# A change to a kernel

A Trainium2 kernel in raw Bass. Each change is traced through the code before it is run; then its result is given, and at the end why.

## The inputs

From the reference program:

~~~python
D_MODEL = 1024
BATCH = 1
SEQ = 512
DEPTH = 2
GRID_W = 64
CTX_LEN = 256
EPS = 1e-6
ADA_CHUNKS = 6
MLA_HEADS = 4
MLA_NOPE = 64
MLA_ROPE = 32
MLA_QK = MLA_NOPE + MLA_ROPE
MLA_V = 64
MLA_Q_LORA = 192
MLA_KV_LORA = 128
ROPE_THETA = 10000.0
Q_BLOCK = 128
GDN_HEADS = 4
GDN_DK = 128
GDN_DV = 128
GDN_CONV = 3
GDN_CHUNK = 64
POOL_WINDOWS = (2, 4, 8, 16)
POOL_GROUP = 64
POOL_WIDTH = POOL_GROUP * len(POOL_WINDOWS)
D_MIX = MLA_HEADS * MLA_V + GDN_HEADS * GDN_DV + POOL_WIDTH
N_EXPERTS = 16
EC_CAPACITY_FACTOR = 2
D_EXPERT = 512
IN_SPLITS = (MLA_Q_LORA, MLA_KV_LORA, MLA_ROPE,
             GDN_HEADS * GDN_DK, GDN_HEADS * GDN_DK, GDN_HEADS * GDN_DV, GDN_HEADS * GDN_DV,
             2 * GDN_HEADS, 2 * GDN_HEADS, POOL_WIDTH)
IN_COLS = sum(IN_SPLITS)
kernel_name = "hybrid_mla_gdn_pool_ecmoe_dit"
~~~

The reference program's inputs, by name, type and shape:

~~~text
x: float32 [1, 512, 1024]
c: float32 [1, 1024]
ctx: float32 [1, 256, 1024]
c_ctx: float32 [1024]
ada_w: float32 [2, 1024, 6144]
ada_b: float32 [2, 6144]
norm1_g: float32 [2, 1024]
norm2_g: float32 [2, 1024]
w_in: float32 [2, 1024, 2672]
mla_q_a_norm: float32 [2, 192]
mla_w_uq: float32 [2, 192, 384]
mla_kv_a_norm: float32 [2, 128]
mla_w_ukv: float32 [2, 128, 512]
mla_q_norm: float32 [2, 96]
mla_k_norm: float32 [2, 96]
gdn_conv_w: float32 [2, 3, 1536]
gdn_a_log: float32 [2, 2, 4]
gdn_dt_bias: float32 [2, 2, 4]
gdn_norm_g: float32 [2, 128]
pool_w: float32 [2, 4, 64, 64]
pool_scale: float32 [2, 256]
w_out: float32 [2, 1024, 1024]
moe_router: float32 [2, 1024, 16]
moe_w_gate: float32 [2, 16, 1024, 512]
moe_w_up: float32 [2, 16, 1024, 512]
moe_w_down: float32 [2, 16, 512, 1024]
~~~

## The kernel

This version passes the check below. Parts that the changes do not touch are left out, as marked.

~~~python
from contextlib import ExitStack
import numpy as np
import concourse.bass as bass
from concourse import mybir
F32 = mybir.dt.float32
ALU = mybir.AluOpType
ACT = mybir.ActivationFunctionType
AX = mybir.AxisListType
P = 128
D = 1024
KD = D // P
CTX = 256
# ... lines 13 to 15 left out
CT = CTX // P
DEPTH = 2
# ... lines 18 to 22 left out
QK = NOPE + ROPE
Q_LORA, KV_LORA = 192, 128
GH = 4
# ... lines 26 to 31 left out
CAP_L = 2 * SEQ // N_EXP
CAP_C = 2 * CTX // N_EXP
# ... lines 34 to 36 left out
LEVELS = 7
HALF = P // 2
LENT = 4
FIRST_CHUNK = 8
SPARE = (2, 3)
# ... lines 42 to 57 left out
SLOTS = 6
# ... lines 59 to 61 left out
SLOT_COLS = 256
BANKS = 8
# ... lines 64 to 70 left out
def shape_constants():
# ... lines 72 to 74 left out
    lev = np.zeros((P, 2, LEVELS, HALF), np.float32)
    half = HALF * (s // HALF)[:, None] + np.arange(HALF)[None, :]
    for n in range(LEVELS - 1):
        b = 1 << n
        same = (s[:, None] // (2 * b)) == (half // (2 * b))
# ... lines 80 to 106 left out
def build_program(nc, A, out):
    ctx = ExitStack()
    with ctx:
        def sb(name, shape):
            return ctx.enter_context(nc.sbuf_tensor(name, shape, F32))
        def sem(name):
            return ctx.enter_context(nc.semaphore(name))
        xT = sb("xT", [P, KD, T])
        hT = sb("hT", [P, KD, T])
        ring = sb("ring", [P, SLOTS, KD * SLOT_COLS])
        big = sb("big", [P, 12 * T])
        sz = sb("sz", [P, 4 * T])
        dT = sb("dT", [P, 2, T])
# ... lines 120 to 123 left out
        lev = sb("lev", [P, 2, LEVELS, HALF])
# ... lines 125 to 143 left out
        psum = ctx.enter_context(nc.psum_tensor("psum", [P, BANKS, 512], F32))
# ... lines 145 to 147 left out
        def at(t, first, shape):
            n = int(np.prod(shape))
            v = t[:, first:first + n]
            if len(shape) == 2:
                return v.rearrange("p (a b) -> p a b", a=shape[0])
            if len(shape) == 3:
                return v.rearrange("p (a b c) -> p a b c", a=shape[0], b=shape[1])
            if len(shape) == 4:
                return v.rearrange("p (a b c d) -> p a b c d", a=shape[0], b=shape[1], c=shape[2])
            return v
# ... lines 158 to 172 left out
        rtrow = dT[0:N_EXP, :, :].rearrange("p c t -> p (c t)")[:, 2 * SLOT_COLS:2 * SLOT_COLS + T]
# ... lines 174 to 181 left out
        KT = at(arena, 0, (H, T))
        QT = at(arena, 4 * T, (H, T))
# ... lines 184 to 186 left out
        PRs = [[PR, at(ring[:, LENT + l, :], 0, (T,))] for l in range(DEPTH)]
        PTs = [[PT, at(ring[:, LENT + l, :], T, (NT, P))] for l in range(DEPTH)]
        G1 = GH * P
        S = at(arena, 0, (2, GH, P))
        gQG = [[at(arena, (2 + 2 * q + d) * G1, (GH, P)) for d in range(2)] for q in range(2)]
        gE = [[at(arena, (6 + 2 * q + d) * G1, (GH, P)) for d in range(2)] for q in range(2)]
        gEB = [at(arena, (10 + d) * G1, (GH, P)) for d in range(2)]
        gE0 = [[at(ring[:, SPARE[l], :], d * G1, (GH, P)) for d in range(2)] for l in range(DEPTH)]
        gEB0 = [[at(ring[:, SPARE[l], :], (2 + d) * G1, (GH, P)) for d in range(2)] for l in range(DEPTH)]
        gV = [at(arena, (12 + d) * G1, (GH, P)) for d in range(2)]
        gK = [at(arena, (14 + d) * G1, (GH, P)) for d in range(2)]
# ... lines 198 to 209 stand in the diff
        eye = lev[:, 0, LEVELS - 1, :]
        szT = at(sz, 0, (4, T))
        arow = dT[:, :, :].rearrange("p c t -> p (c t)")[:, 0:2 * SLOT_COLS].rearrange("p (a c) -> p a c", a=2)
        hrow = at(big, 0, (NT, D))
        n_slot = KD * SLOT_COLS
# ... lines 215 to 217 left out
        places = [at(big, NT * D, (KD, SLOT_COLS)), xT[:, :, 0:CTX], at(sz, 0, (2, D)), at(arena, 7 * T, (2, D)),
                  at(big, CT * D, (2, D)), at(big, CT * D + n_slot, (2, D))]
        assert CTX == SLOT_COLS and NT * D + n_slot <= 12 * T
# ... lines 221 to 224 left out
        tkw = dT[0:CTX_ROW + N_EXP, :, :].rearrange("p c t -> p (c t)")[:, 2 * SLOT_COLS:2 * SLOT_COLS + SEQ]
# ... lines 226 to 259 left out
        slot_full = [sem("slot_full%d" % i) for i in range(SLOTS)]
# ... lines 261 to 280 left out
        where = {}
        uses = [0] * BANKS
# ... lines 283 to 299 left out
        def product_ready(eng, key, i=None):
            b, n, per = where[key]
            eng.wait_ge(bank_full[b], plus(n + 1, per, i))
            return psum[:, b, :]
        def read_out(ins, key):
            ins.then_inc(bank_free[where[key][0]], 1)
        def evacuated(eng, key, i=None):
            b, n, per = where[key]
            eng.wait_ge(bank_free[b], plus(n + 1, per, i))
# ... lines 309 to 314 left out
        def row_jobs(l):
            first = CT if l else 0
# ... lines 317 to 335 left out
        def channel_parameters(eng, l):
            for dst, src in (
# ... lines 338 to 347 left out
                eng.dma_start(dst, src).then_inc(sems[l]["pcol"], 16)
        block = ctx.enter_context(nc.Block())
        @block.tensor
        def _(pe):
            held = []
            def claim(key):
                while turn[0] % BANKS in held:
                    turn[0] += 1
                b = turn[0] % BANKS
                turn[0] += 1
                if uses[b]:
                    pe.wait_ge(bank_free[b], uses[b])
                where[key] = (b, uses[b], 0)
                uses[b] += 1
                return psum[:, b, :]
            def done(ins, key):
                ins.then_inc(bank_full[where[key][0]], 1)
# ... lines 365 to 377 left out
            def stay_warm(n):
# ... lines 379 to 382 left out
                if uses[b]:
                    pe.wait_ge(bank_free[b], uses[b])
# ... lines 385 to 442 left out
            for l in range(DEPTH):
# ... lines 444 to 463 left out
                def chunk(key, w, c0, c1, which):
                    bs = [(g, claim(key + (g,))) for g in which]
# ... lines 466 to 521 left out
                def project(n):
                    kind, i = jobs[n]
# ... lines 524 to 532 left out
                def turn_rows(n):
                    kind, i = jobs[n]
# ... lines 535 to 562 left out
                def gate_steps():
                    for m in range(4):
                        if m % 2 == 0:
                            w = weights(("in", l, 9 + m // 2))
                        bs = [(g, ("in", l, "z%d" % m, g)) for g in segs]
                        bs = [(g, key, claim(key)) for g, key in bs]
# ... lines 569 to 598 left out
                def weighted(n):
                    i, h = calls[n]
                    nk = sum(keys_of(i))
                    if h == 0:
                        claim(("o", l, i))
                        held.append(where[("o", l, i)][0])
                    b = psum[:, where[("o", l, i)][0], :]
# ... lines 606 to 612 left out
                    else:
                        done(m, ("o", l, i))
                        held.remove(where[("o", l, i)][0])
                def turn_attention(n):
                    i, h = calls[n]
                    if h == H - 1:
                        key = ("at", l, i)
                        b = claim(key)
                        evacuated(pe, ("o", l, i))
# ... lines 622 to 629 stand in the diff
                        m = f(b[:, h * P:(h + 1) * P], h)
                    done(m, key)
                def gdn_piece(what, j, d):
# ... lines 633 to 635 left out
                    if what == "g" and j == 0:
                        heads(("g", l, j, d), lambda o, h: pe.matmul(
                            o, lhsT=gb[:, 0, i, d * GH + h:d * GH + h + 1].to_broadcast([P, P]), rhs=tri[:, d, :],
                            start=True, stop=True))
                    elif what == "kk":
                        heads(("kk", l, j, d), lambda o, h: pe.matmul(
                            o, lhsT=qkvT[:, GH + h, t], rhs=qkvT[:, GH + h, t], start=True, stop=True))
                    elif what == "qk" and use_o:
                        heads(("qk", l, j, d), lambda o, h: pe.matmul(
                            o, lhsT=qkvT[:, GH + h, t], rhs=qkvT[:, h, t], start=True, stop=True))
                    elif what == "kv":
# ... lines 647 to 650 left out
                    elif what == "wt":
                        evacuated(pe, ("kr", l, j, d))
                        pe.wait_ge(s["xd"], j + 1)
                        evacuated(pe, ("u6", l, j))
                        heads(("wt", l, j, d), lambda o, h: pe.matmul(
                            o, lhsT=gK[d][:, h, :], rhs=gX[:, d, h, :], start=True, stop=True))
                    elif what == "v":
# ... lines 658 to 662 left out
                        for h in range(GH):
                            o = b[:, h * P:(h + 1) * P]
                            m = pe.matmul(o, lhsT=gX[:, d, h, :], rhs=gV[d][:, h, :], start=True, stop=j == 0)
                            if j:
                                m = pe.matmul(o, lhsT=gK[d][:, h, :], rhs=S[:, d, h, :], start=False, stop=True)
                        done(m, ("v", l, j, d))
                    elif what == "go" and use_o:
                        b = claim(("go", l, j, d))
# ... lines 671 to 679 left out
                        done(m, ("go", l, j, d))
                    elif what == "st" and j < NT - 1:
# ... lines 682 to 684 left out
                def gdn_between(j, slot):
# ... lines 686 to 688 left out
                        gdn_piece("qk", 0, slot - 1)
                    if l == 0:
# ... lines 691 to 707 stand in the diff
                        pe.wait_ge(s["gbd"], 1)
                        for d in range(2):
                            m = pe.matmul(b[:, d * NT * GH:(d + 1) * NT * GH], lhsT=tri[:, d, :],
                                          rhs=gb[:, 0, :, d * GH:(d + 1) * GH], start=True, stop=True)
                        done(m, ("gc", l))
# ... lines 713 to 717 left out
                    if n == 3:
                        evacuated(pe, ("gc", l))
                        b = claim(("gt", l))
                        done(pe.transpose(b[0:2 * NT * GH, 0:P], gc.rearrange("p d i h -> p (d i h)"), ident[:, :]),
# ... lines 722 to 726 left out
                for n, (i, h) in enumerate(calls):
# ... lines 728 to 734 left out
                    for part, nk in enumerate(keys_of(i)):
# ... lines 736 to 740 left out
                        done(m, key)
# ... lines 742 to 748 left out
                for c in range(2):
                    for g in segs:
                        key = ("pm", l, c, g)
                        b = claim(key)
                        pe.wait_ge(s["pool"], c + 1)
                        t0, n = SEGS[g]
                        done(pe.matmul(b[:, 0:n], lhsT=poolw[:, c, :], rhs=dT[:, c, t0:t0 + n], start=True,
# ... lines 756 to 758 left out
                lent_prior[l] = last_in[LENT + 1 - l]
                spare_prior[l] = last_in[SPARE[l]]
                for j in range(NT):
                    x = gXC[j % 2]
                    if j:
                        diagonal_blocks(j)
# ... lines 765 to 818 stand in the diff
                for what in ("wt", "v", "go"):
                    for d in range(2):
                        gdn_piece(what, NT - 1, d)
                def head_squares(h):
                    pe.wait_ge(s["osq"], h + 1)
                    for g in segs:
                        t0, n = SEGS[g]
                        key = ("on", l, h, g)
                        b = claim(key)
                        done(pe.matmul(b[:, 0:n], lhsT=ones[:, :], rhs=sqb[:, h % 2, t0:t0 + n], start=True,
                                       stop=True), key)
                out_w, out_b = {}, {}
                def out_part(n, ks):
                    if n // 2 not in out_w:
                        out_w[n // 2] = weights(("out", l, n // 2))
                    if n not in out_b:
                        out_b[n] = [(g, claim(("y", l, n, g))) for g in segs]
                        held.extend(where[("y", l, n, g)][0] for g in segs)
# ... lines 837 to 863 left out
                bs = [(g, claim(("rtT", l, g))) for g in segs]
# ... lines 865 to 915 left out
                def pair(claim_, done_, weights_, free_, here, i, nxt):
# ... lines 917 to 958 left out
                    def down(q, ys):
# ... lines 960 to 970 left out
                        if need_ctx:
                            for f in range(2):
                                for c in range(2):
                                    for e in range(2):
                                        r = (2 * c + e) * CAP_C
                                        h0 = 2 * P + (2 * e + f) * CAP_C
# ... lines 977 to 1072 left out
                with pe.Fori(0, PAIRS - 1) as i:
# ... lines 1074 to 1077 left out
                    def done2(ins, name):
                        ins.then_inc(bank_full[where[("moe", l, name)][0]], 1)
                    def weights2(n, k):
# ... lines 1081 to 1084 left out
                        pe.wait_ge(slot_full[slot_of[m]], i * (16 * ringed // SLOTS) + 16 * (nth_in[m] + 1))
# ... lines 1086 to 1123 left out
        def _(sp):
# ... lines 1125 to 1147 left out
            def part_of_pair(n, l, first, part):
# ... lines 1149 to 1155 left out
                if part < SLOTS:
                    sp.dma_start(slot(n, KD // 2, 2 * SLOT_COLS), src).then_inc(slot_full[slot_of[n]], 16)
                else:
                    dst = places[part - SLOTS]
                    if part == SLOTS:
                        dst = at(big, NT * D, (KD // 2, 2 * SLOT_COLS))
                    if part == SLOTS + 1:
                        src = src.rearrange("p k (j c) -> p (k j) c", j=2)
                    sp.dma_start(dst, src).then_inc(place_full[(part - SLOTS) // 2], 16)
            def expert(n, l, e, m):
                if m < 4:
# ... lines 1167 to 1169 left out
                    dst = slot(n, KD, SLOT_COLS)
                else:
                    src = A["moe_w_down"][l, e].rearrange("(k p) d -> p k d", p=P)[:, 2 * (m - 4):2 * (m - 4) + 2, :]
                    dst = slot(n, 2, D)
                sp.dma_start(dst, src).then_inc(slot_full[slot_of[n]], 16)
# ... lines 1175 to 1193 left out
            for l in range(DEPTH):
                while loads[n][0] in ("ada", "in", "out"):
                    kind, m, g = loads[n]
                    if kind == "in":
                        columns(n, A["w_in"][m], *IN_LOADS[g][1:])
                        if IN_LOADS[g][0] == "kvr":
                            c0 = IN_LOADS[g][2] - IN_LOADS[g][1]
                            dst = ring[:, slot_of[n], :].rearrange("p (k c) -> p k c", k=KD)[:, :, c0:c0 + 16]
                            src = A["w_in"][m].rearrange("(k p) c -> p k c", p=P)[:, :, OFF[7]:OFF[9]]
                            sp.dma_start(dst, src).then_inc(sems[l]["abw"], 16)
# ... lines 1204 to 1259 left out
        def _(act):
# ... lines 1261 to 1272 left out
            def inverse_roots(l, dst, keys, bias, scale):
# ... lines 1274 to 1280 left out
                act.activation(dst[:, t0:T], dst[:, t0:T], ACT.Exp, scale=-0.5).then_inc(sems[l]["rinv"], 1)
# ... lines 1282 to 1331 left out
            for dst, name in ((tri[:, :, :], "k_tri"), (rope[:, :, :, :], "k_rope"),
                              (poolc[:, :, :], "k_pool"), (lev[:, :, :, :], "k_lev")):
                act.dma_start(dst, A[name]).then_inc(s_const, 16)
            for l in range(DEPTH):
# ... lines 1336 to 1378 left out
                def turned(n):
                    kind, i = jobs[n]
                    key = (kind + "t", l, i)
                    b = product_ready(act, key)
                    dst = (KT if kind == "k" else QT)[0:QK, :, i * P:(i + 1) * P]
# ... lines 1384 to 1438 left out
                def turned_att(i):
                    b = product_ready(act, ("at", l, i))
                    read_out(act.copy(QT[:, 0:2, i * P:(i + 1) * P],
                                      b[:, 0:2 * P].rearrange("p (c t) -> p c t", c=2)), ("at", l, i))
                def gate_out(m):
                    for g in segs:
                        t0, w = SEGS[g]
# ... lines 1446 to 1452 stand in the diff
                        if j:
                            act.wait_ge(s["xg"], 2 * (j - 1) + d + 1)
# ... lines 1455 to 1464 left out
                    elif what == "wt":
                        b = product_ready(act, ("wt", l, j, d))
                        read_out(act.mul(gK[d].rearrange("p h c -> p (h c)"), b, -1.0), ("wt", l, j, d))
                def decay_rows(j, d):
                    if j >= 2 and (need_ctx or tile_of(d, j - 2) >= CT):
                        product_ready(act, ("go", l, j - 2, d))
                    elif j >= 2:
# ... lines 1472 to 1504 left out
                for n, (i, h) in enumerate(calls):
# ... lines 1506 to 1527 left out
                    if len(parts) == 2:
# ... lines 1529 to 1532 left out
                        read_out(act.copy(PTs[l][n % 2][:, 4:6, :].rearrange("p j c -> p (j c)"), b[:, 0:2 * P]), key)
# ... lines 1534 to 1537 left out
                act.copy(mixT[:, 0:2, t_first:T], QT[:, 0:2, t_first:T]).then_inc(s["att"], 1)
# ... lines 1539 to 1544 left out
                    decay_rows(1, d)
                for j in range(NT):
                    gdn_between(j, 0)
# ... lines 1548 to 1561 stand in the diff
                    gdn_piece("wt", NT - 1, d)
                for d in range(2):
# ... lines 1564 to 1608 left out
                def pair(here, i, nxt):
# ... lines 1610 to 1644 left out
        def _(dve):
            chain = [0, 0]
            def link(ins, l):
                chain[l] += 1
                ins.then_inc(sems[l]["dve"], 1)
                dve.wait_ge(sems[l]["dve"], chain[l])
# ... lines 1651 to 1688 left out
            for l in range(DEPTH):
# ... lines 1690 to 1754 left out
                def scale_rows(n):
                    kind, i = jobs[n]
# ... lines 1757 to 1822 left out
                def row_max(n):
# ... lines 1824 to 1829 left out
                    for part, nk in enumerate(parts):
                        b = product_ready(dve, ("s", l, i, h, part))
                        link(dve.reduce_max(mx[:, n % 2, part:part + 1], b[:, 0:nk * P], AX.X), l)
# ... lines 1833 to 1835 left out
                def attention_out(n):
# ... lines 1837 to 1839 left out
                    if i >= CT:
                        link(dve.tensor_tensor(rden, sm[:, i % 2, :, 0], sm[:, i % 2, :, 1], ALU.add), l)
                    else:
                        link(dve.tensor_copy(rden, sm[:, i % 2, :, 0]), l)
                    link(dve.reciprocal(rden, rden), l)
                    b = product_ready(dve, ("o", l, i))
                    for c in range(2):
                        m = dve.tensor_tensor(
                            att_of(i)[:, c, :].rearrange("p (h c) -> p h c", h=2),
                            b[:, c * P:(c + 1) * P].rearrange("p (h c) -> p h c", h=2),
                            rden[:, 2 * c:2 * c + 2].unsqueeze(2).to_broadcast([P, 2, DV]), ALU.mult)
# ... lines 1851 to 1857 stand in the diff
                    use_o = need_ctx or i >= CT
                    key = (what, l, j, d)
                    if what == "g":
# ... lines 1861 to 1867 left out
                        if j == 0:
                            dve.tensor_tensor(gt4[:, 0, d, 0, :], b[:, :, end], g1, ALU.subtract)
                            read_out(dve.tensor_tensor(gE0[l][d], b, g1.unsqueeze(2).to_broadcast([P, GH, P]),
                                                       ALU.subtract), key)
                            return
                        dve.tensor_tensor(gE[j % 2][d], b, g1.unsqueeze(2).to_broadcast([P, GH, P]), ALU.subtract)
                        if j >= 2:
                            evacuated(dve, ("st", l, j - 2, d))
                        dve.tensor_tensor(gt4[:, j % 2, d, 0, :], b[:, :, end], g1, ALU.subtract)
                        dve.tensor_copy(gt4[:, j % 2, d, 1, :], b[:, :, end]).then_inc(s["xg"], 1)
                    elif what == "kk":
                        b = product_ready(dve, key).rearrange("p (h c) -> p h c", h=GH)
# ... lines 1880 to 1892 stand in the diff
                        x = gE[j % 2][d].rearrange("p h c -> p (h c)")
                        read_out(dve.tensor_tensor(x, b, x, ALU.mult), key)
                    elif what == "kv":
# ... lines 1896 to 1898 left out
                        dve.tensor_tensor(gK[d], b, bg[:, d, i, :].unsqueeze(2).to_broadcast([P, GH, P]), ALU.mult)
                        read_out(dve.tensor_tensor(gKD[d], b, gt4[:, j % 2, d, 0, :].unsqueeze(2).to_broadcast(
# ... lines 1901 to 1904 left out
                        read_out(dve.tensor_tensor(gV[d], b, be.unsqueeze(2).to_broadcast([P, GH, P]), ALU.mult), key)
                    elif what == "v":
                        b = product_ready(dve, key)
                        read_out(dve.tensor_copy(gV[d].rearrange("p h c -> p (h c)"), b), key)
                    elif what == "go" and use_o:
                        b = product_ready(dve, key).rearrange("p (h c) -> p h c", h=GH)
                        o = mixT[:, 2:2 + GH, i * P:(i + 1) * P]
                        first = [tile_of(1 - d, x) for x in range(NT)].index(i) > j
                        if first:
# ... lines 1914 to 1916 left out
                    elif what == "st" and j < NT - 1:
# ... lines 1918 to 1926 left out
                def gdn_between(j, slot):
                    for what, i, d in between(j, slot):
                        gdn_piece(what, i, d)
# ... lines 1930 to 1941 stand in the diff
                        read_out(dve.tensor_copy(gc.rearrange("p d i h -> p (d i h)"), b[:, 0:2 * NT * GH]), ("gc", l))
                    if n == 1:
# ... lines 1944 to 1948 left out
                    if n == 2:
                        dve.wait_ge(s["egc"], 1)
                        for d in range(2):
                            link(dve.tensor_tensor(bg[:, d, :, :], bg[:, d, :, :], gb[:, 1, :, d * GH:(d + 1) * GH],
# ... lines 1953 to 1961 left out
                for n, (i, h) in enumerate(calls):
# ... lines 1963 to 1984 left out
                for j in range(NT):
                    if j:
                        inverse_of_blocks(j)
# ... lines 1988 to 1996 stand in the diff
                    key = ("u6", l, j)
                    b = product_ready(dve, key)[:, 0:GH * HALF].rearrange("p (h c) -> p h c", h=GH)
                    for d in range(2):
                        r, c = rows_of[d], rows_of[1 - d]
                        m = dve.tensor_copy(gX[r, d, :, c], b[r, :, :])
                    read_out(m, key)
                    gdn_between(j, 2 * LEVELS - 2)
# ... lines 2004 to 2009 left out
                for h in range(GH):
# ... lines 2011 to 2013 left out
                    link(dve.tensor_tensor(o, o, r, ALU.mult), l)
# ... lines 2015 to 2085 left out
                def pair(here, i, nxt):
# ... lines 2087 to 2090 left out
                    dve.tensor_copy(gnow.unsqueeze(1), now).then_inc(s["cur"], 1)
# ... lines 2092 to 2144 left out
        def _(pool):
            chain = [0, 0]
            def link(ins, l):
                chain[l] += 1
                ins.then_inc(sems[l]["pool_e"], 1)
                pool.wait_ge(sems[l]["pool_e"], chain[l])
# ... lines 2151 to 2158 left out
            def parameters(l):
                s = sems[l]
                for dst, src in (
# ... lines 2162 to 2174 left out
                    pool.dma_start(dst, src).then_inc(s["par"], 16)
            for l in range(DEPTH):
# ... lines 2177 to 2192 left out
                for c in range(2):
# ... lines 2194 to 2207 left out
                    for g in segs:
# ... lines 2209 to 2217 left out
                        else:
                            link(m, l)
                if l == 0:
                    pool.wait_ge(s["zrow"], 1)
                    pool.dma_start(accD.rearrange("(i p) d -> p i d", p=P),
                                   zeros.unsqueeze(1).to_broadcast([P, SEQ // P, D])).then_inc(s["scat"], 16)
                pool.wait_ge(s["par"], 16 * PAR_DMAS)
                jobs, units = row_jobs(l)
                for n, (kind, i) in enumerate(jobs):
                    pool.wait_ge(s["rowa"], n + 1)
                    r = rows[:, n % 2, :, :]
                    w = rown[:, 0 if kind == "k" else 1, :].unsqueeze(1).to_broadcast([P, H, QK])
                    m = pool.tensor_tensor(r, r, w, ALU.mult)
                    if i >= CT:
                        link(m, l)
                        x = r[:, :, NOPE:QK]
                        link(pool.tensor_tensor(rot1, x, rope[:, i - CT, 0, :].unsqueeze(1).to_broadcast(
# ... lines 2235 to 2237 left out
                        for a in range(2):
                            link(pool.tensor_tensor(rot2[:, :, :, a, :], x4[:, :, :, 1 - a, :],
                                                    s4[:, :, a, :].unsqueeze(1).to_broadcast([P, H, 2, ROPE // 4]),
                                                    ALU.mult), l)
                        m = pool.tensor_tensor(x, rot1, rot2.rearrange("p h g a e -> p h (g a e)"), ALU.add)
                    m.then_inc(s["row2"], 1)
# ... lines 2244 to 2250 stand in the diff
                    for d in range(2):
                        pool.wait_ge(s["dex"], 2 * j + d + 1)
# ... lines 2253 to 2255 left out
                        pool.tensor_tensor(gEB[d] if j else gEB0[l][d], gE[j % 2][d] if j else gE0[l][d],
                                           gb[:, 1, i, d * GH:(d + 1) * GH].unsqueeze(2)
                                           .to_broadcast([P, GH, P]), ALU.mult).then_inc(s["eb"], 1)
                    if j:
                        one_sided(j)
                def one_sided(j):
                    for d in range(2):
                        if need_ctx or tile_of(d, j) >= CT:
                            pool.wait_ge(s["eb"], 2 * j + d + 1)
                            pool.tensor_tensor(gE[j % 2][d], gE[j % 2][d] if j else gE0[l][d],
# ... lines 2266 to 2290 stand in the diff
                    for d in range(2):
                        i = tile_of(d, j)
# ... lines 2293 to 2300 left out
                pool.wait_ge(s["ml"], 3)
                if l == 0:
                    pool.wait_ge(s["dm"], 2)
                for d in range(2):
                    link(pool.memset(gX[rows_of[1 - d], d, :, rows_of[d]], 0.0), l)
                for j in range(NT):
# ... lines 2307 to 2318 stand in the diff
                    if j + 1 < NT:
# ... lines 2320 to 2328 stand in the diff
                        queries(j + 1)
                product_ready(pool, ("rt", l))
# ... lines 2331 to 2344 left out
                for p in range(PAIRS):
                    if p == 1:
                        product_ready(pool, ("first", l, "x3"))
                    elif p:
                        product_ready(pool, ("moe", l, "x3"), p - 2)
                    for g in reversed(segs):
                        dst, n = (xlat, 2 * CAP_L) if g else (xctx, 2 * CAP_C)
# ... lines 2352 to 2393 left out
~~~

## The check

Each version is built for the chip and then run in the instruction-level simulator with its race detector on. The run must end, and the outputs must be finite and agree with the reference within bounds. A version can fail by a data race, a semaphore race, a deadlock, NaN or inf, wrong values, a read of memory that it has not written, or a refusal by the build. The simulator fills memory that was never written with NaN and refuses most reads of bytes that still belong to an earlier tile.

## Change 1, to the kernel above

~~~diff
--- before.py
+++ after.py
@@ -198,12 +198,15 @@
         gKD = [at(arena, (16 + d) * G1, (GH, P)) for d in range(2)]
         def lent_views(l):
             with_p, other = ring[:, LENT + l, :], ring[:, LENT + 1 - l, :]
-            xc = [at(t, c * G1, (2, 2, GH * HALF)).rearrange("p d x (h c) -> p d x h c", h=GH)
-                  for t, c in ((other, 0), (with_p, 2))]
-            return (at(with_p, 0, (2, GH, P)), xc, at(other, 2 * G1, (2, GH, HALF)),
-                    [at(other, 3 * G1 + q * GH * HALF, (GH, HALF)) for q in range(2)],
-                    at(with_p, 3 * G1, (2, GH, HALF)))
-        gAS = at(dT[:, :, :].rearrange("p c t -> p (c t)"), 2 * SLOT_COLS, (2, GH, HALF))
+            xc = [at(t, c * G1, (2, 2 * GH, HALF)) for t, c in ((other, 0), (with_p, 2))]
+            return (at(with_p, 0, (2, GH, P)), xc, [at(other, 2 * G1 + q * GH * HALF, (GH, HALF)) for q in range(2)])
+        XB, XTB = (1, 2, 3, 4), (6, 7, 0, 5)
+        gA0 = ring[:, LENT:SLOTS, 3 * G1:4 * G1].rearrange("p d (s c) -> p d s c", s=2 * GH)
+        gA = at(dT[:, :, :].rearrange("p c t -> p (c t)"), 2 * SLOT_COLS, (2, 2 * GH, HALF))
+        def x_half(h, n):
+            return n % 2 if h == 3 else 0
+        def xt_half(h, n):
+            return n % 2 if h == 3 else 1 if h < 2 else 0
         gML = [at(mlaw, q * G1, (2, GH, HALF)) for q in range(2)]
         gW = at(wbuf, 0, (2, GH, HALF))
         gZ = at(wbuf, 0, (GH, HALF))
@@ -622,8 +625,13 @@
                         for c in range(2):
                             m = pe.transpose(b[:, c * P:(c + 1) * P], att_of(i)[:, c, :], ident[:, :])
                         done(m, key)
-                gX, gXC, gAC, gAO, _ = lent_views(l)
+                gX, gXC, gAO = lent_views(l)
                 j_out = 0 if need_ctx else CT
+                def claim_more(key, first):
+                    b = where[first][0]
+                    where[key] = (b, uses[b], 0)
+                    uses[b] += 1
+                    return psum[:, b, :]
                 def heads(key, f, wait=None):
                     b = claim(key)
                     for h in range(GH):
@@ -691,17 +699,61 @@
                         if slot < 2 * ADA_CHUNK:
                             ada_load(slot % 2)
                 rows_of = [slice(r * HALF, (r + 1) * HALF) for r in range(2)]
-                across = [(rows_of[r], rows_of[1 - r]) for r in range(2)]
                 def diagonal_blocks(j):
                     pe.wait_ge(s["ml"], (LEVELS - 1) * j + 1)
+                    keys = ("t0o", l, j), ("t0d", l, j)
+                    bs = [claim(key) for key in keys]
                     for d in range(2):
-                        key = ("t0", l, j, d)
-                        b = claim(key)
-                        for h in range(GH):
-                            for r, o in across:
-                                m = pe.matmul(b[o, h * HALF:(h + 1) * HALF], lhsT=gML[0][r, d, h, :], rhs=eye[r, :],
-                                              start=True, stop=True)
-                        done(m, key)
+                        for i in range(2):
+                            for kind, h in enumerate((i, 2 + i)):
+                                c = (2 * d + i) * HALF
+                                for k in range(2):
+                                    r, o = rows_of[k ^ x_half(h, 1)], rows_of[k ^ xt_half(h, 1)]
+                                    m = pe.matmul(bs[kind][o, c:c + HALF], lhsT=gML[0][r, d, h, :], rhs=eye[r, :],
+                                                  start=True, stop=True)
+                                if (d, i) == (1, 1):
+                                    done(m, keys[kind])
+                def level_factor(j, n, x):
+                    bs = [None, None]
+                    for d in range(2):
+                        keys = ("zo", l, j, d, n), ("zd", l, j, d, n)
+                        for kind in range(2):
+                            if d == 0:
+                                bs[kind] = claim(keys[kind])
+                            else:
+                                claim_more(keys[kind], ("zd" if kind else "zo", l, j, 0, n))
+                        if n > 1:
+                            evacuated(pe, ("xb", l, j, d, n - 1))
+                        elif d == 0:
+                            evacuated(pe, ("t0o", l, j))
+                            evacuated(pe, ("t0d", l, j))
+                        for i, pair in enumerate(((0, 3), (1, 2))):
+                            if i and n > 1:
+                                evacuated(pe, ("x", l, j, d, n - 1))
+                            for kind, h in enumerate(pair):
+                                c = (2 * d + h % 2) * HALF
+                                for k in range(2):
+                                    t, o = rows_of[k ^ xt_half(h, n)], rows_of[k ^ x_half(h, n)]
+                                    m = pe.matmul(bs[kind][o, c:c + HALF], lhsT=gML[n % 2][t, d, h, :],
+                                                  rhs=x[t, d, XTB[h], :], start=True, stop=True)
+                                if i:
+                                    done(m, keys[kind])
+                def level_update(j, n, x, d):
+                    keys = ("x", l, j, d, n), ("xb", l, j, d, n)
+                    bs = [claim(key) for key in keys]
+                    for kind in range(2):
+                        evacuated(pe, ("zd" if kind else "zo", l, j, d, n))
+                    same, other = ((2, 1), (0, 0), (1, 0), (2, 0)), ((3, 0), (3, 1), (0, 1), (1, 1))
+                    for i in range(GH):
+                        for kind, (h, transposed) in enumerate((same[i], other[i])):
+                            for k in range(2):
+                                a = rows_of[k ^ x_half(h, n)]
+                                o = rows_of[k ^ (xt_half(h, n + 1) if transposed else x_half(h, n + 1))]
+                                w, v = gW[a, d, h, :], x[a, d, XB[h], :]
+                                m = pe.matmul(bs[kind][o, i * HALF:(i + 1) * HALF], lhsT=v if transposed else w,
+                                              rhs=w if transposed else v, start=True, stop=True)
+                            if i == GH - 1:
+                                done(m, keys[kind])
                 def first_chunk(n):
                     if n == 0:
                         b = claim(("gc", l))
@@ -765,54 +817,35 @@
                     gdn_between(j, 0)
                     for n in range(1, LEVELS - 1):
                         pe.wait_ge(s["ml"], (LEVELS - 1) * j + n + 1)
-                        for d in range(2):
-                            key = ("z", l, j, d, n)
-                            b = claim(key)
-                            evacuated(pe, ("xb", l, j, d, n - 1) if n > 1 else ("t0", l, j, d))
-                            for h in range(GH):
-                                for r, o in across:
-                                    m = pe.matmul(b[r, h * HALF:(h + 1) * HALF], lhsT=gML[n % 2][o, d, h, :],
-                                                  rhs=x[o, d, 1, h, :], start=True, stop=True)
-                            done(m, key)
+                        level_factor(j, n, x)
                         gdn_between(j, 2 * n - 1)
                         if n == 1:
                             pe.wait_ge(s["x0"], j + 1)
                         for d in range(2):
-                            key, other = ("x", l, j, d, n), ("xb", l, j, d, n)
-                            b = claim(key)
-                            b2 = claim(other)
-                            if n > 1:
-                                evacuated(pe, ("x", l, j, d, n - 1))
-                            evacuated(pe, ("z", l, j, d, n))
-                            for h in range(GH):
-                                for r in rows_of:
-                                    m = pe.matmul(b[r, h * HALF:(h + 1) * HALF], lhsT=gW[r, d, h, :],
-                                                  rhs=x[r, d, 0, h, :], start=True, stop=True)
-                                for r, o in across:
-                                    m2 = pe.matmul(b2[o, h * HALF:(h + 1) * HALF], lhsT=x[r, d, 0, h, :],
-                                                   rhs=gW[r, d, h, :], start=True, stop=True)
-                            done(m, key)
-                            done(m2, other)
+                            level_update(j, n, x, d)
                         gdn_between(j, 2 * n)
-                    key = ("z6", l, j)
-                    b = claim(key)
+                    keys = ("z6d", l, j), ("z6o", l, j)
+                    bs = [claim(key) for key in keys]
                     for d in range(2):
                         evacuated(pe, ("xb", l, j, d, LEVELS - 2))
-                    for h in range(GH):
-                        for d in range(2):
-                            m = pe.matmul(b[rows_of[d], h * HALF:(h + 1) * HALF], lhsT=gAO[j % 2][rows_of[d], h, :],
-                                          rhs=x[rows_of[d], d, 1, h, :], start=True, stop=True)
-                    done(m, key)
+                        evacuated(pe, ("x", l, j, d, LEVELS - 2))
+                    for i in range(2):
+                        for kind, h in enumerate((i, 2 + i)):
+                            for d in range(2):
+                                t = rows_of[1 - d ^ xt_half(h, LEVELS - 1)]
+                                m = pe.matmul(bs[kind][rows_of[d], i * HALF:(i + 1) * HALF], lhsT=gAO[j % 2][t, h, :],
+                                              rhs=x[t, d, XTB[h], :], start=True, stop=True)
+                            if i:
+                                done(m, keys[kind])
                     gdn_between(j, 2 * LEVELS - 3)
                     key = ("u6", l, j)
                     b = claim(key)
-                    evacuated(pe, ("z6", l, j))
-                    for d in range(2):
-                        evacuated(pe, ("x", l, j, d, LEVELS - 2))
+                    evacuated(pe, ("z6d", l, j))
+                    evacuated(pe, ("z6o", l, j))
                     for h in range(GH):
                         for d in range(2):
                             r = rows_of[d]
-                            m = pe.matmul(b[r, h * HALF:(h + 1) * HALF], lhsT=x[r, d, 0, h, :], rhs=gZ[r, h, :],
+                            m = pe.matmul(b[r, h * HALF:(h + 1) * HALF], lhsT=x[r, d, XB[h], :], rhs=gZ[r, h, :],
                                           start=True, stop=True)
                     done(m, key)
                     gdn_between(j, 2 * LEVELS - 2)
@@ -1446,7 +1479,7 @@
                         key = ("in", l, "z%d" % m, g)
                         b = product_ready(act, key)
                         read_out(act.copy(szT[:, m, t0:t0 + w], b[:, 0:w]), key)
-                gX, gXC, gAC, gAO, _ = lent_views(l)
+                gX, gXC, gAO = lent_views(l)
                 def gdn_piece(what, j, d):
                     if what == "g":
                         e = gE[j % 2][d] if j else gE0[l][d]
@@ -1548,14 +1581,15 @@
                     for n in range(1, LEVELS - 1):
                         gdn_between(j, 2 * n - 1)
                         for d in range(2):
-                            for w, name in ((1, "xb"), (0, "x")):
+                            for w, name in ((GH, "xb"), (0, "x")):
                                 key = (name, l, j, d, n)
                                 b = product_ready(act, key)[:, 0:GH * HALF]
-                                read_out(act.copy(gXC[j % 2][:, d, w, :, :].rearrange("p h c -> p (h c)"), b), key)
+                                read_out(act.copy(gXC[j % 2][:, d, w:w + GH, :].rearrange("p h c -> p (h c)"), b), key)
                         gdn_between(j, 2 * n)
-                    key = ("z6", l, j)
-                    b = product_ready(act, key)
-                    read_out(act.mul(gZ.rearrange("p h c -> p (h c)"), b[:, 0:GH * HALF], -1.0), key)
+                    for w, name in ((0, "z6d"), (2, "z6o")):
+                        key = (name, l, j)
+                        b = product_ready(act, key)[:, 0:2 * HALF]
+                        read_out(act.mul(gZ[:, w:w + 2, :].rearrange("p h c -> p (h c)"), b, -1.0), key)
                     gdn_between(j, 2 * LEVELS - 3)
                     gdn_between(j, 2 * LEVELS - 2)
                 for d in range(2):
@@ -1851,7 +1885,7 @@
                     read_out(m, ("o", l, i))
                 dve.wait_ge(s_const, 16 * CONST_DMAS)
                 dve.wait_ge(s_sum, 16)
-                gX, gXC, gAC, gAO, gAS0 = lent_views(l)
+                gX, gXC, gAO = lent_views(l)
                 rows_of = [slice(r * HALF, (r + 1) * HALF) for r in range(2)]
                 def gdn_piece(what, j, d):
                     i = tile_of(d, j)
@@ -1880,13 +1914,14 @@
                         dve.wait_ge(s["eb"], 2 * j + d + 1)
                         if j:
                             dve.wait_ge(s["ml"], (LEVELS - 1) * j)
-                        across, decay = (gAS, gEB[d]) if j else (gAS0, gEB0[l][d])
+                        a, decay = (gA, gEB[d]) if j else (gA0, gEB0[l][d])
                         for r in range(2):
                             c = slice(r * HALF, (r + 1) * HALF)
-                            dve.tensor_tensor(gAC[c, d, :, :], b[c, :, c], decay[c, :, c], ALU.mult)
-                            dve.tensor_tensor(across[rows_of[1 - r], d, :, :], b[c, :, c], decay[c, :, c], ALU.mult)
+                            dve.tensor_tensor(a[c, d, 0:GH, :], b[c, :, c], decay[c, :, c], ALU.mult)
+                            dve.tensor_tensor(a[rows_of[1 - r], d, GH:2 * GH, :], b[c, :, c], decay[c, :, c], ALU.mult)
                         c, r = rows_of[d], rows_of[1 - d]
-                        read_out(dve.tensor_tensor(gAO[j % 2][c, :, :], b[r, :, c], decay[r, :, c], ALU.mult), key)
+                        dve.tensor_tensor(gAO[j % 2][c, 0:2, :], b[r, 0:2, c], decay[r, 0:2, c], ALU.mult)
+                        read_out(dve.tensor_tensor(gAO[j % 2][r, 2:4, :], b[r, 2:4, c], decay[r, 2:4, c], ALU.mult), key)
                     elif what == "qk" and use_o:
                         b = product_ready(dve, key)
                         dve.wait_ge(s["dm"], 2 * (j - j_out) + d + 1)
@@ -1930,12 +1965,14 @@
                     if j == 0 and slot in (1, 2):
                         gdn_piece("qk", 0, slot - 1)
                 j_out = 0 if need_ctx else CT
-                eyes = eye.unsqueeze(1).to_broadcast([P, GH, HALF])
+                eyes = eye.unsqueeze(1).unsqueeze(1).to_broadcast([P, 2, 2, HALF])
+                eyes2 = eye.unsqueeze(1).to_broadcast([P, 2, HALF])
                 def inverse_of_blocks(j):
-                    for d in range(2):
-                        key = ("t0", l, j, d)
-                        b = product_ready(dve, key)[:, 0:GH * HALF].rearrange("p (h c) -> p h c", h=GH)
-                        read_out(dve.tensor_tensor(gXC[j % 2][:, d, 1, :, :], eyes, b, ALU.subtract), key)
+                    x = gXC[j % 2]
+                    for name, dst in (("t0o", x[:, :, XTB[0]:XTB[1] + 1, :]), ("t0d", x[:, :, XTB[2]:XTB[3] + 1:5, :])):
+                        key = (name, l, j)
+                        b = product_ready(dve, key)[:, 0:GH * HALF].rearrange("p (d h c) -> p d h c", d=2, h=2)
+                        read_out(dve.tensor_tensor(dst, eyes, b, ALU.subtract), key)
                 def first_chunk(n):
                     if n == 0:
                         b = product_ready(dve, ("gc", l))
@@ -1988,9 +2025,11 @@
                     gdn_between(j, 0)
                     for n in range(1, LEVELS - 1):
                         for d in range(2):
-                            key = ("z", l, j, d, n)
-                            b = product_ready(dve, key)[:, 0:GH * HALF].rearrange("p (h c) -> p h c", h=GH)
-                            read_out(dve.tensor_tensor(gW[:, d, :, :], eyes, b, ALU.subtract), key)
+                            for h0, name in ((0, "zo"), (2, "zd")):
+                                key = (name, l, j, d, n)
+                                b = product_ready(dve, key)[:, 2 * d * HALF:2 * (d + 1) * HALF]
+                                read_out(dve.tensor_tensor(gW[:, d, h0:h0 + 2, :], eyes2,
+                                                           b.rearrange("p (h c) -> p h c", h=2), ALU.subtract), key)
                         gdn_between(j, 2 * n - 1)
                         gdn_between(j, 2 * n)
                     gdn_between(j, 2 * LEVELS - 3)
@@ -2244,7 +2283,7 @@
                 pool.wait_ge(s["gbd"], 1)
                 pool.wait_ge(s["lmul"], 2 * GH)
                 product_ready(pool, ("gc", l))
-                gX, gXC, gAC, gAO, gAS0 = lent_views(l)
+                gX, gXC, gAO = lent_views(l)
                 rows_of = [slice(r * HALF, (r + 1) * HALF) for r in range(2)]
                 j_out = 0 if need_ctx else CT
                 def decays(j):
@@ -2266,25 +2305,32 @@
                                                tri[:, d, :].unsqueeze(1).to_broadcast([P, GH, P]), ALU.mult
                                                ).then_inc(s["dm"], 1)
                 def masked(n, j):
-                    pool.tensor_tensor(gML[n % 2], gAC if n == 0 else gAS if j else gAS0, lev[:, :, n, :].unsqueeze(2).to_broadcast([P, 2, GH, HALF]),
-                                       ALU.mult).then_inc(s["ml"], 1)
+                    a = gA if j else gA0
+                    first = a[:, :, 0:2, :] if n == 0 else a[:, :, GH:GH + 2, :]
+                    second = a[:, :, 2:8:5, :] if n == 0 or n % 2 else a[:, :, 2:4, :]
+                    mask = lev[:, :, n, :].unsqueeze(2).to_broadcast([P, 2, 2, HALF])
+                    pool.tensor_tensor(gML[n % 2][:, :, 0:2, :], first, mask, ALU.mult)
+                    pool.tensor_tensor(gML[n % 2][:, :, 2:4, :], second, mask, ALU.mult).then_inc(s["ml"], 1)
+                def mask_read(j, n):
+                    product_ready(pool, ("zo", l, j, 1, n))
+                    product_ready(pool, ("zd", l, j, 1, n))
                 def begin(j):
                     for d in range(2):
                         evacuated(pool, ("kk", l, j, d))
                     if j:
-                        product_ready(pool, ("z", l, j - 1, 1, 4))
+                        mask_read(j - 1, 4)
                     masked(0, j)
                     pool.wait_ge(s["ml"], (LEVELS - 1) * j + 1)
                     if j >= 2:
                         product_ready(pool, ("u6", l, j - 2))
-                    pool.tensor_tensor(gXC[j % 2][:, :, 0, :, :], eye.unsqueeze(1).unsqueeze(1).to_broadcast(
+                    pool.tensor_tensor(gXC[j % 2][:, :, XB[0]:XB[0] + GH, :], eye.unsqueeze(1).unsqueeze(1).to_broadcast(
                         [P, 2, GH, HALF]), gML[0], ALU.subtract).then_inc(s["x0"], 1)
                     if j:
-                        product_ready(pool, ("z", l, j - 1, 1, 5))
+                        mask_read(j - 1, 5)
                     masked(1, j)
                 def third_mask(j):
-                    for d in range(2):
-                        product_ready(pool, ("t0", l, j, d))
+                    product_ready(pool, ("t0o", l, j))
+                    product_ready(pool, ("t0d", l, j))
                     pool.wait_ge(s["x0"], j + 1)
                     masked(2, j)
                 def queries(j):
@@ -2307,12 +2353,13 @@
                     if j:
                         third_mask(j)
                     for n in range(3, LEVELS - 1):
-                        product_ready(pool, ("z", l, j, 1, n - 2))
+                        mask_read(j, n - 2)
                         masked(n, j)
                     if j + 1 < NT:
                         decays(j + 1)
                     for d in range(2):
                         evacuated(pool, ("xb", l, j, d, LEVELS - 2))
+                        evacuated(pool, ("x", l, j, d, LEVELS - 2))
                         if j:
                             product_ready(pool, ("v", l, j - 1, d))
                     pool.wait_ge(s["ml"], (LEVELS - 1) * (j + 1))
@@ -2320,9 +2367,15 @@
                         pool.wait_ge(s["eb"], 2 * j + 4)
                         if j + 1 >= j_out:
                             pool.wait_ge(s["dm"], 2 * (j + 1 - j_out) + 2)
-                    link(pool.tensor_copy(gX[rows_of[0], :, :, rows_of[0]], gXC[j % 2][rows_of[1], :, 1, :, :]), l)
-                    pool.tensor_copy(gX[rows_of[1], :, :, rows_of[1]], gXC[j % 2][rows_of[0], :, 1, :, :]
-                                     ).then_inc(s["xd"], 1)
+                    x = gXC[j % 2]
+                    for k in range(2):
+                        r, o = rows_of[k], rows_of[1 - k]
+                        link(pool.tensor_copy(gX[r, :, 0:2, r], x[o, :, XTB[0]:XTB[1] + 1, :]), l)
+                        m = pool.tensor_copy(gX[r, :, 2:4, r], x[r, :, XTB[2]:XTB[3] + 1:5, :])
+                        if k == 0:
+                            link(m, l)
+                        else:
+                            m.then_inc(s["xd"], 1)
                     pool.wait_ge(s["xd"], j + 1)
                     if j + 1 < NT:
                         begin(j + 1)
~~~

### Trace

1. Hunks in order.
 - Views: `xc` becomes [P,2,8,64], indexed by `XB` and `XTB`. `gA0` takes columns 3·G1..4·G1 of ring slots 4 and 5. `gA` takes dT columns 512..1535 (previously to 1023). `gAO` moves to 2·G1 of `other`. `x_half`/`xt_half` are added.
 - PE: `claim_more`, and new `diagonal_blocks` (t0o/t0d), `level_factor` (zo/zd), `level_update` (x/xb), z6d/z6o and u6.
 - ACT: copies of four slots, and two halves of `gZ`.
 - DVE: kk writes `a` and `gAO`; `inverse_of_blocks` and the `gW` subtraction are split by bank.
 - Pool: `masked` becomes two instructions; `mask_read`, `begin`, `third_mask` and the copies into `gX` change.

2. Do the views fit? G1 = 512, and a ring slot holds 2048 columns. `gA0` is 8·64 = 512 columns per d, ending at 2048. `gA` is 1024 columns from 512, ending at 1536 = 2·768, the end of `dT`. The added columns belong to `dT[:, 1, 256:768]`, read by the "pm" matmuls. DVE writes `gA` only for j ≥ 1, after a kk product issued in the j loop, later on PE than "pm". Matmuls complete in program order, so this closes.

3. Does `gXC[1]` (`with_p`, 1024..2047) trample `gA0` (1536..2047 there)? `begin(1)` follows every `masked(n, 0)` on Pool, and t0 of j=1 waits `ml` ≥ 7. DVE's t0 write follows that product. The overlap is ordered.

4. Do slot numbers agree? `same` fills slots 0..3 with head 2 transposed, then heads 0, 1, 2 plain: `XTB[2]=0`, `XB[0..2]=1,2,3`. `other` fills 4..7 with head 3 plain, head 3 transposed, heads 0 and 1 transposed: 4, 5, 6, 7. ACT copies "xb" to 4..7 and "x" to 0..3. DVE's initial writes use 6:8 and 0:6:5 = slots 0 and 5. Pool's plain write uses 1:5. All eight slots are written before level 1 is done with them.

5. Do the halves agree? `masked(0)` takes slots 0, 1, 2 and 7, so head 3 lies across, matching `x_half(3,1)=1`. At n=1, head 3's transpose has half 1 and the mask takes slot 7. At n=2 both are half 0 and the mask takes 2:4. At n=5 it is slot 7 again. After n=5 the halves are for n=6, which is 0. In z6, `1 - d ^ xt_half` means (1−d)^half: heads 0,1 read rows d, heads 2,3 read rows 1−d. `gAO` is written at exactly those rows. `u6` uses block d at rows d. The values agree.

6. Do row tiles share a bank × quadrant? In t0o, zo and xb the input half is always the opposite of the output half; in t0d, zd, x and z6d it is always the same; z6o is opposite. Each bank × quadrant therefore receives one row tile. The Trainium skill's PSUM page warns that different row tiles in one bank × quadrant collide; these groups avoid it.

7. Are the copies safe against earlier reads? `level_update` finishes kind 1 last, and ACT takes "xb" first, so every read of that d precedes both copies. In `level_factor`, heads 0 and 3 need slots 6 and 5 after the "xb" wait; heads 1 and 2 need slots 7 and 0 after the added "x" wait. For n=1 both t0 readouts and `x0` are waited. `gW` is waited by `evacuated` on zo and zd. These close.

8. Is `masked` ordered? Its first instruction has no increment; its second raises `ml`. Each Q7 core works its own partitions and starts the second after its share of the first, and the second completes only when all eight cores finish. Both instructions use matching partitions throughout. Overwriting `gML[n % 2]` waits for zo and zd of d=1 at n−2, the last PE readers. For n=2 it waits t0o, t0d and `x0`. This closes as far as printed lines show.

9. Do the semaphore counts work with `claim_more`? Suppose zo claims bank b with `uses[b]` = 5. d=0 gets n=5, d=1 gets n=6, and `uses` becomes 7. DVE waits `bank_full[b]` ≥ 6, then ≥ 7, and each read adds one to `bank_free[b]`. The next claim waits for 7. No other claim falls between the two halves, so counts neither stall nor alias. `pe.matmul(..., start=True)` clears bits over the bank, but every group is a single matmul, so no partial sum is lost.

10. What orders PE's d=1 writes after DVE's d=0 read? With d=0, PE writes columns 0..127 of both banks and calls `done(m, keys[kind])`. DVE then passes `product_ready` and reads `b = product_ready(dve, key)[:, 2 * d * HALF:2 * (d + 1) * HALF]`, all 128 partitions, columns 0..127. PE meanwhile enters d=1: `claim_more` only renames the bank and contains no `wait_ge`.

11. Can another wait close step 10? At n=1 the branch `elif d == 0` gives d=1 no wait at all, so its matmuls into columns 128..255 follow immediately. At n=3 the d=1 waits are "xb" and "x" of n=2, read by ACT from other products; neither depends on DVE having read zo/zd of d=0 at n=3. At n=5 it is the same. `evacuated(pe, ("zo", ...))` appears only in `level_update`, after both d are issued. Nothing orders DVE's reads before the writes.

12. Are disjoint columns enough? Bytes do not overlap, so an address-only comparison would be silent. The PSUM page of the Trainium skill states that a TensorE write and a VectorE read in one bank × 32-partition quadrant collide even at disjoint columns, with no arbitration. The outputs cover both halves, so all four quadrants meet. The removed version claimed a fresh bank per d, and `claim` carried `pe.wait_ge(bank_free[b], uses[b])`; that protection left with the block.

13. Remaining places. t0 shares a bank between both d too, but `done` comes only at (1,1), so DVE reads after the last write. z6d/z6o use separate banks, with `done` at i=1. The `gX` copies wait for "xb" and "x" and use `link` between them. Legality: new DVE and Pool operands have at most three free dims, Pool touches no PSUM, and DVE takes one PSUM input each.

14. Weighing: values, slots, halves and counts agree. The fault found is step 10, met first at j=0, n=1: DVE reading zo for d=0 while PE writes d=1 into the same bank. The remaining doubt is whether the detector treats bank sharing as a conflict where the bytes are disjoint. A PSUM bank conflict is the expected first failure.

Verdict before the run: it fails with a data race (chance of passing: 38 in 100).

### Result

The version failed with a data race.

~~~text
PsumBankConflict: PSUM bank conflict (core 0): DVE READ(psum) and the earlier PE WRITE(psum) both use PSUM bank 5, partitions 0-31, and nothing orders them: the earlier instruction is PE instruction #906 and engine DVE is only synchronized with PE instructions through #899.
Prior Instruction I-1341 :  PE Matmult out=[dt.float32@psum_set+2752:[[4096, 64], [1, 64]]] in=[dt.float32@ring_set+797632:[[12288, 64], [1, 64]], dt.float32@mlaw_set+82752:[[1280, 64], [1, 64]]] start_tensor_calc=True stop_tensor_calc=True tile_size=(64, 64) tile_position=(64, 0) 
Current Instruction I-13345 : DVE TensorTensor wait:S[bank_full5]>=28 out=[dt.float32@wbuf_set:[[512, 128], [1, 128]]] in=[dt.float32@lev_set+384:[[896, 128], [0, 2], [1, 64]], dt.float32@psum_set+2560:[[4096, 128], [1, 128]]] op=AluOpType.subtract  update:S[bank_free5]++1
~~~

## Trying a fix

Step 10 found it. `bank_full5` ≥ 28 admits DVE's d=0 read from `psum_set+2560`; PE #906 writes d=1, head 1 at `psum_set+2752`, same bank 5, while DVE knows PE only through #899. A repair must give each d its own `zo` and `zd` banks.

~~~diff
--- before.py
+++ after.py
@@ -628,9 +628,4 @@
                 gX, gXC, gAO = lent_views(l)
                 j_out = 0 if need_ctx else CT
-                def claim_more(key, first):
-                    b = where[first][0]
-                    where[key] = (b, uses[b], 0)
-                    uses[b] += 1
-                    return psum[:, b, :]
                 def heads(key, f, wait=None):
                     b = claim(key)
@@ -715,12 +710,7 @@
                                     done(m, keys[kind])
                 def level_factor(j, n, x):
-                    bs = [None, None]
                     for d in range(2):
                         keys = ("zo", l, j, d, n), ("zd", l, j, d, n)
-                        for kind in range(2):
-                            if d == 0:
-                                bs[kind] = claim(keys[kind])
-                            else:
-                                claim_more(keys[kind], ("zd" if kind else "zo", l, j, 0, n))
+                        bs = [claim(key) for key in keys]
                         if n > 1:
                             evacuated(pe, ("xb", l, j, d, n - 1))
~~~

Each `claim` takes the next bank and waits for its earlier readers, so DVE's d=0 read no longer shares a bank with d=1 writes. Column offsets, keys and one increment per use remain. The other printed groups signal after their last write. Two more claims per level shift bank rotation and bring reuse nearer, so a stall through left-out readers, or a hidden race at later chunks, remains possible but less likely than a pass. Chance of passing: 83 in 100.

The patched version passed the check.

The run bears out the cause: with separate `zo` and `zd` banks for each d, no conflict or stall appears; the patched version was not run on a chip. The patch cures the fault. The try's "must" is too strong: PE's d=1 writes could instead wait for DVE's d=0 reads, or both d could be signalled only after the last write, as the `t0o` and `t0d` groups are. The patch gives up sharing one bank between both d, and each level claims four such banks in place of two. Slots, halves, masks and column offsets stay. Removing `claim_more` only drops unused code. The printed lines show no other place to mend.

## Why change 1 failed

The deciding rule is on the Trainium skill's PSUM page: a TensorE write and a VectorE read must not meet in one bank × 32-partition quadrant, disjoint columns included. Before the change, `claim(key)` for each d gave each product a bank of its own, and its `bank_free` wait guarded reuse. On a chip, accesses that overlap in time raise `PSUM_COLLISION`, and the reader mostly gets wrong data; not run.

The trace in hindsight. The forecast before the run was right. Steps 10 to 12 decided it, and they hold. Step 14's doubt, whether the detector treats bank sharing as a conflict where bytes are disjoint, is settled: it does. Step 14's first place, j=0 and n=1, agrees with the operands, which fix an even j and an odd n but neither j=0 nor n=1 itself. Step 8 closes only as far as printed lines show, and step 2 relies on the left-out schedule for when the later kk pieces run. The patched version keeps the new slots, halves and masks, so its pass supports steps 4, 5 and 7 within the simulator.

To carry over. When a change packs two products into one PSUM bank and they share a quadrant, check that PE's writes of the second wait for the reader of the first, or that the reader waits until PE has written both. Disjoint columns in the same quadrants do not separate the engines.
